# A change to a kernel

A Trainium2 kernel in raw Bass. Each change is traced through the code before it is run; then its result is given, and at the end why.

## The inputs

From the reference program:

~~~python
D_MODEL = 2048
BATCH = 1
SEQ = 512
DEPTH = 1
GRID_W = 64
ROPE_THETA = 10000.0
Q_BLOCK = 128
EPS = 1e-6
HEAD_DIM = 128
HA = 8
HKV = 2
G_A = HA // HKV
HB = 8
QK_NOPE = 128
QK_ROPE = 64
V_DIM = 128
KV_RANK = 512
QK_B = QK_NOPE + QK_ROPE
W_QA = HA * HEAD_DIM
W_KA = HKV * HEAD_DIM
W_VA = HKV * HEAD_DIM
W_QB = HB * QK_B
W_CKV = KV_RANK
W_KPE = QK_ROPE
W_IN = W_QA + W_KA + W_VA + W_QB + W_CKV + W_KPE
MIX_A = HA * HEAD_DIM
MIX_B = HB * V_DIM
MIX_W = MIX_A + MIX_B
D_FF = 4 * D_MODEL
N_MOD = 6
kernel_name = "hybrid_gqa_mla_axialrope_block"
_drawn_inputs = setup_inputs
def setup_inputs(seed: int = 0) -> dict:
    key = jax.random.key(seed)
    ks = jax.random.split(key, 20)
    f = jnp.float32
    def w(k, shape, fan_in):
        return jax.random.normal(k, shape, f) * (fan_in ** -0.5)
    def gain(k, shape):
        return 1.0 + 0.05 * jax.random.normal(k, shape, f)
    L = DEPTH
    return {
        "x": jax.random.normal(ks[0], (BATCH, SEQ, D_MODEL), f),
        "c": jax.random.normal(ks[1], (BATCH, D_MODEL), f),
        "w_ada": w(ks[2], (L, D_MODEL, N_MOD * D_MODEL), D_MODEL),
        "b_ada": 0.02 * jax.random.normal(ks[3], (L, N_MOD * D_MODEL), f),
        "g_pre_attn": gain(ks[4], (L, D_MODEL)),
        "w_in": w(ks[5], (L, D_MODEL, W_IN), D_MODEL),
        "g_q_a": gain(ks[6], (L, HEAD_DIM)),
        "g_k_a": gain(ks[7], (L, HEAD_DIM)),
        "g_ckv": gain(ks[8], (L, KV_RANK)),
        "w_kv_b": w(ks[9], (L, KV_RANK, HB * (QK_NOPE + V_DIM)), KV_RANK),
        "g_out_a": gain(ks[10], (L, MIX_A)),
        "g_out_b": gain(ks[11], (L, MIX_B)),
        "w_out": w(ks[12], (L, MIX_W, D_MODEL), MIX_W),
        "g_post_attn": gain(ks[13], (L, D_MODEL)),
        "g_pre_mlp": gain(ks[14], (L, D_MODEL)),
        "w_mlp_in": w(ks[15], (L, D_MODEL, D_FF), D_MODEL),
        "w_mlp_out": w(ks[16], (L, D_FF, D_MODEL), D_FF),
        "g_post_mlp": gain(ks[17], (L, D_MODEL)),
    }
def setup_inputs(seed=0):
    import zlib
    import numpy as np
    out = dict(_drawn_inputs(seed))
    spreads = {}
    factors = {'g_pre_attn': 7.518,
     'g_q_a': 8.0,
     'g_k_a': 8.0,
     'g_ckv': 3.505,
     'g_out_a': 3.224,
     'g_out_b': 3.352}
    for name, (base, spread) in spreads.items():
        noise = np.random.default_rng([zlib.crc32(name.encode()), seed]).standard_normal(out[name].shape)
        drawn = base * np.exp(spread * noise) if base else spread * noise
        out[name] = __import__('jax').numpy.asarray(drawn.astype(out[name].dtype))
    for name, factor in factors.items():
        out[name] = (out[name] * factor).astype(out[name].dtype)
    return out
~~~

## The kernel

This version passes the check below. Parts that the changes do not touch are left out, as marked.

~~~python
import math
from contextlib import ExitStack
import numpy as np
import concourse.bass as bass
from concourse import mybir
F32, F32R = mybir.dt.float32, mybir.dt.float32r
ACT, ALU, AX = mybir.ActivationFunctionType, mybir.AluOpType, mybir.AxisListType
P = 128
T = 512
NT = T // P
D = 2048
KD = D // P
COLS = 512
NB = D // COLS
QROWS = 2
RING = 4
# ... lines 17 to 27 left out
UNITS_D = KD // QROWS
X_BANKS = 4
TURN_BANK = (4, 5, 7, 4)
START_RING, PROJ_RING = 2 * RING, 6
HALF = 2 * COLS
# ... lines 33 to 46 left out
    after = [u for u, w in w_after(c).items() if w == i][0]
# ... lines 48 to 66 left out
MLP_N = UP_UNITS
GATE_AFTER = (6, 8, 14, 15)
GATE_N = len(GATE_AFTER)
MLP_RAW_N = MLP_N + GATE_N
# ... lines 71 to 78 stand in the diff
DN_W = MLP_W + MLP_N * GROUPS
DN_UNITS = 2 * SLOTS
PRODUCTS = (("11", 0), ("12", 1), ("11", 2), ("22", 3), ("e", 4), ("21", 6), ("21", 5))
# ... lines 82 to 85 left out
class At:
# ... lines 87 to 92 left out
    def count(self, times=1, more=0, each=1):
        fixed = times * (self.const // each) + more
        return fixed if self.i is None else self.i * (times * self.per // each) + fixed
# ... lines 96 to 107 left out
        self.engine, self.sem, self.n, self.loop = engine, sem, 0, 0
# ... lines 109 to 117 left out
def build(nc, a, out, x1_dram, y_dram):
    with ExitStack() as ctx:
# ... lines 120 to 122 left out
        def sb(name, kb, shape, dtype=F32):
            size = int(np.prod(shape)) * 4
            assert int(kb * KB) + size <= 53000 * 4, name
            return nc.alloc_sbuf_tensor_at(name, [P] + list(shape), dtype, offset=base + int(kb * KB))
# ... lines 127 to 132 left out
        ident = small("ident", [P])
# ... lines 134 to 136 left out
        bias = small("bias", [6 * KD])
# ... lines 138 to 144 left out
        gsc_m = small("gsc_m", [KD])
        shf_m = small("shf_m", [KD])
        stat = small("stat", [NT, 4])
        stat_v = small("stat_v", [NT, 4])
        stat_s = small("stat_s", [NT, 4])
        rstd = small("rstd", [NT, 4])
# ... lines 151 to 156 left out
        hi = [sb(f"hi{i}", 20 + 4 * i, [QROWS, COLS], F32R) for i in range(RING)]
        lo = [sb(f"lo{i}", 36 + 4 * i, [QROWS, COLS], F32R) for i in range(RING)]
# ... lines 159 to 170 left out
        h2_hi, h2_lo = sb("h2_hi", 52, [KD, T], F32R), sb("h2_lo", 84, [KD, T], F32R)
# ... lines 172 to 174 left out
        z_tok = sb("z_tok", 116, [NT, D])
# ... lines 176 to 179 left out
        ckv = sb("ckv", 172, [KR, T])
        sq = sb("sq", 152, [T])
        sq_sum = sb("sq_sum", 148, [2, T])
        x_res = sb("x_res", 148, [NT, D])
        start_acc = [sb(f"start_acc{i}", at, [COLS]) for i, at in enumerate((188, 190, 192, 202, 148, 150, 152, 154))]
        sum_at = lambda s, q: start_acc[(4 if s >= 2 else 0) + 2 * (s % 2) + q]
        q_park = sb("q_park", 156, [4, T])
        mod_acc = [sb(f"mod_acc{i}", at, [HALF]) for i, at in enumerate((180, 152, 180, 180))]
# ... lines 188 to 191 left out
        tab_t = sb("tab_t", 190, [2, T])
        tok = sb("tok", 194, [NT, COLS])
        vec_rows = sb("vec_rows", 194, [2, P])
        h_f32 = [sb(f"h_f32_{i}", 194 + 2 * i, [T]) for i in range(4)]
        tmp = [sb(f"tmp{i}", 202 + 2 * i, [COLS]) for i in range(2)]
        c_hi, c_lo = sb("c_hi", 186, [KR, T], F32R), sb("c_lo", 148, [KR, T], F32R)
        pt_hi, pt_lo = sb("pt_hi", 186, [NT, T], F32R), sb("pt_lo", 194, [NT, T], F32R)
        ga_acc = sb("ga_acc", 202, [2, COLS])
        gm_acc = sb("gm_acc", 180, [D])
        part = sb("part", 188, [NT, COLS])
# ... lines 202 to 207 stand in the diff
        acc = [sb(f"acc{i}", (76, 84, 92, 100, 108, 132, 140)[i], [2, 2, COLS]) for i in range(SLOTS)]
        y_use = [sb(f"y_use{k}", (168, 196, 52, 60, 68, 124, 116)[k], [PAIRS, 2, HALF_T], F32R) for k in range(SLOTS)]
        old = [4 + 4 * ((MLP_RAW_END + k) % RING) for k in range(RING)]
        halves_at = lambda name, at: [sb(f"{name}_{h}", at[h], [2, COLS]) for h in range(2)]
# ... lines 212 to 216 left out
        x1_back = [sb(f"x1_back{t}", (188, 76, 92, 108)[t], [D]) for t in range(NT)]
        z_last = sb("z_last", 68, [NT, COLS])
        sq_junk = sb("sq_junk", 204, [COLS])
        psum = ctx.enter_context(nc.psum_tensor("bank", [P, 8, COLS], F32))
        bank = [psum[:, i, :] for i in range(8)]
        sets = (bank[0:4], bank[4:8])
        w_ada = a["w_ada"].rearrange("l (u q p) n -> (l u) p q n", q=QROWS, p=P)
        w_ada_k = a["w_ada"].rearrange("l (k p) n -> (l k) p n", p=P)
        w_ada_m = a["w_ada"].rearrange("l (k p) (m d) -> (l k) p m d", p=P, m=6)
        w_in = a["w_in"].rearrange("l (u q p) n -> (l u) p q n", q=QROWS, p=P)
        w_in4 = a["w_in"].rearrange("l (u q p) n -> (l u) p q n", q=4, p=P)
        w_kv = a["w_kv_b"].rearrange("l (u q p) (h e) -> (l u) p q h e", q=QROWS, p=P, h=HEADS)
# ... lines 229 to 235 left out
        x1_d = x1_dram.rearrange("(t p) d -> t p d", p=P)
# ... lines 237 to 240 left out
        raw_used, hi_ready, w_used = sems("raw_used hi_ready w_used")
# ... lines 242 to 260 left out
        o_hi_done, o_ready, a_out, b_tile, b_sum, z_done, row_done = sems("o_hi_done o_ready a_out b_tile b_sum z_done row_done")
        ga_summed, ga_reduced, comb_ready, rows_landed = sems("ga_summed ga_reduced comb_ready rows_landed")
        gm_reduced, gm_copied, comb_m_ready = sems("gm_reduced gm_copied comb_m_ready")
        res_landed, x1_var, x1_sqrt, x1_ready, x1_sq, x1_rstd, xn_rest = sems("res_landed x1_var x1_sqrt x1_ready x1_sq x1_rstd xn_rest")
        xn_ready, xn_turned, x1_saved = sems("xn_ready xn_turned x1_saved")
        h2_mid, h2_hi_done, h2_ready = sems("h2_mid h2_hi_done h2_ready")
# ... lines 267 to 275 left out
        q_b = a["w_in"].rearrange("l (u q p) n -> (l u) p q n", q=QROWS, p=P)[:, :, :, 1536:3072].rearrange(
            "u p q (h e) -> u p q h e", h=HEADS)
        Q_B = 1536
        q_cols = lambda h: slice(Q_B + 192 * h, Q_B + 192 * h + P)
# ... lines 280 to 286 left out
        def bias_row(b, j):
            return {1: 0, 2: UNITS_D, 3: UNITS_D + 4}[b] + j
        flat_rows = lambda x: x.rearrange("p a n -> p (a n)")
# ... lines 290 to 295 stand in the diff
        def at_out(n, j):
            r = 3 * j if j < 4 else 2 * j + 4
            if isinstance(n, int):
                return At(OUT_RAW + OUT_RAW_N * n + r), At(OUT_W + OUT_W_N * n + j)
            return At(OUT_RAW + r, n, OUT_RAW_N), At(OUT_W + j, n, OUT_W_N)
        def at_mlp(g, j):
            before = sum(u < j for u in GATE_AFTER)
            if not isinstance(g, int):
                return At(MLP_RAW_FIRST + before + j, g, MLP_RAW_N), At(MLP_W + j, g, MLP_N)
            if g == 0:
                return At(MLP_RAW + 2 * before + j), At(MLP_W + j)
            if g == GROUPS - 1:
                return At(MLP_RAW_LAST + j), At(MLP_W + MLP_N * g + j)
            return At(MLP_RAW_FIRST + MLP_RAW_N * g + before + j), At(MLP_W + MLP_N * g + j)
        def gate_units(g, j):
# ... lines 311 to 313 left out
            r = at_mlp(g, j)[0]
# ... lines 315 to 339 left out
        def _(sp):
            def load(at, source, n=COLS * QROWS, shape=None):
                if at.i is not None or at.const >= at.depth:
                    sp.wait_ge(raw_used, at.count(1, 1 - at.depth))
# ... lines 344 to 359 left out
            sp.dma_start(ident[:], a["ident"]).then_inc(const_landed, 16)
            def start_weights(c, i):
# ... lines 362 to 369 left out
                sp.wait_ge(raw_used, at.count(1, 1 - at.depth))
                if at.const < 2 * START_RING:
                    sp.wait_ge(row_summed, at.const - START_RING + 1)
                for to, width, cols in parts:
                    dst = raw[at.slot()][:].rearrange("p q n -> p (q n)")[:, to:to + 4 * width].rearrange("p (q n) -> p q n", q=4)
                    sp.dma_start(dst, w_in4[c % NB, :, :, cols]).then_inc(raw_landed[at.slot()], 16)
# ... lines 376 to 388 left out
            for b in range(1, PROJ_BLOCKS + 1):
                for j in range(UNITS_D):
                    at = raw_at(b, j)
                    if PROJ[b] == "rot":
                        sp.wait_ge(raw_used, at.count(1, 1 - RING))
# ... lines 394 to 409 left out
            for j in range(KV_UNITS):
                at = At(KV_RAW + 2 * j)
                sp.wait_ge(raw_used, at.count(1, 1 - RING))
                blk, u = j // 2, j % 2
                for q in range(QROWS):
                    src = w_kv[u, :, q, 4 * (blk % 2):4 * (blk % 2) + 4, P * (blk // 2):P * (blk // 2) + P]
# ... lines 416 to 439 left out
            def weights(g, np, blk, halves=(0, 1), free=lambda: None):
                n = 2 * np + (blk in ("12", "22"))
                src = [w_dn[1 if blk[0] == "2" else 0, :, bass.ds(g * PAIRS + 2 * h, 2), n * COLS:(n + 1) * COLS] for h in halves]
# ... lines 443 to 445 left out
            def values(g, k, free=lambda: None):
                dst = y_use[k][:].rearrange("p j m n -> p (j m n)").bitcast(F32)
                src = y_dram[g, k] if isinstance(g, int) else y_dram[bass.ds(g, 1), k].rearrange("g p j n -> (g p) j n")
# ... lines 449 to 514 left out
            for t in range(NT):
                for first, blocks in ((0, 2), (2, 2)) if t < NT - 1 else ((0, 2), (2, 1), (3, 1)):
                    sp.wait_ge(out_ready, 4 * t + first + blocks)
                    cols = slice(first * COLS, (first + blocks) * COLS)
# ... lines 519 to 540 left out
        def _(act):
            def split_hi(r, w, pairs=None):
                wait_raw(act, r)
                if w.i is not None or w.const >= RING:
                    act.wait_ge(w_used, w.count(1, 1 - RING))
                for dst, src in (pairs or [(hi[w.slot()][:], raw[r.slot()][:])]):
                    ins = nc.scalar.activation(dst, src, ACT.Copy)
                ins.then_inc(hi_ready, 1)
# ... lines 549 to 560 left out
            def x_copies(t):
                for kk in range(NT):
                    act.wait_ge(x_turned, NT * t + kk + 1)
                    src = bank[(NT * t + kk) % X_BANKS][:].rearrange("p (k n) -> p k n", k=4)
# ... lines 565 to 570 left out
            def start_w_hi(c, i):
                at, w = StartAt(start_w(c, i)), At(start_n(c, i))
                flat = lambda x: x[:].rearrange("p q n -> p (q n)")
                dst, src = flat(hi[w.slot()]), flat(raw[at.slot()])
# ... lines 575 to 658 left out
            def turned_copy(b):
                for n in range(TURNS[b]):
                    act.wait_ge(turned, TURNS_SUM[b] + n + 1)
                    src = sets[b % 2][n][:]
# ... lines 663 to 733 left out
            act.wait_ge(w_used, KV_W + 6)
# ... lines 735 to 742 left out
            def exp(t, H):
                act.wait_ge(nb_ready, H * 4 + (t + 1))
                nc.scalar.activation(prob[:, t, :], bank[t][:], ACT.Exp, bias=top[:, t:t + 1], accum_out=total[:, t:t + 1]).then_inc(exp_done, 1)
            def normalise(t, H):
                act.wait_ge(rt_ready, H * 2 + (t + 1))
                nc.scalar.activation(prob[:, t, :], prob[:, t, :], ACT.Copy, scale=rtotal[:, t:t + 1]).then_inc(p_act_ready, 1)
            def head_out(H):
                nc.scalar.activation(flat(q_o[:, bass.ds(H - 1, 1), :]), bank[6][:], ACT.Copy)
            def head_squares(H):
                act.wait_ge(sq_ready, H - 1)
                nc.scalar.activation(sq[:], bank[6][:], ACT.Square).then_inc(o_done, 1)
            def turned_hi(t, H):
                act.wait_ge(p_turned, H * 4 + (t + 1))
                nc.scalar.activation(pt_hi[:, :, t * P:(t + 1) * P], bank[TURN_BANK[t]][:].rearrange("p (c n) -> p c n", c=NT), ACT.Copy).then_inc(pt_hi_done, 1)
            def o_high(i):
                k = O_ORDER[i]
                nc.scalar.activation(o_hi[:, k, :], q_o[:, k, :], ACT.Copy, scale=gains[:, 3 * KD + k:3 * KD + k + 1]).then_inc(o_hi_done, 1)
# ... lines 760 to 814 left out
            def a_part(n):
                act.wait_ge(r_ready, 1)
                if isinstance(n, int):
                    act.wait_ge(w_used, OUT_W + OUT_W_N * n + 4)
                else:
                    act.wait_ge(w_used, n * OUT_W_N + (OUT_W + 4))
                act.wait_ge(z_done, n * 4)
                for t in range(NT):
                    nc.scalar.activation(part[:, t, :], bank[t][:], ACT.Copy, scale=r_out[:, 1, t:t + 1]).then_inc(a_out, 1)
            def square(n, t):
                act.wait_ge(z_done, n * 4 + (t + 1))
                dst = row_sq[:, t, bass.ds(n, 1)]
                nc.scalar.activation(part[:, t, :], part[:, t, :], ACT.Square, accum_out=dst).then_inc(row_done, 1)
            with act.Fori(0, NB - 1) as n:
                out_his(n, range(4, 8))
                a_part(n)
                for j in range(4):
                    split_hi(at_out(n, j)[0].plus(OUT_RAW_N), at_out(n, j)[1].plus(OUT_W_N))
                for t in range(NT):
                    square(n, t)
                act.wait_ge(row_done, n * 4 + 4)
            out_his(NB - 1, range(4, 8))
            a_part(NB - 1)
            def root(count, t, c):
                act.wait_ge(x1_var, count)
                nc.scalar.activation(stat_s[:, t, c:c + 1], stat_v[:, t, c:c + 1], ACT.Sqrt).then_inc(x1_sqrt, 1)
            def square_last(t):
                act.wait_ge(b_sum, (NB - 1) * 4 + t + 1)
                if t == 0:
                    act.wait_ge(mod_read, MODS + 4)
                if t >= 2:
                    act.wait_ge(row_done, (NB - 1) * 4 + t - 1)
# ... lines 847 to 852 stand in the diff
                    root(2 * t, t - 1, 1)
                root(2 * t + 1, t, 0)
# ... lines 855 to 884 stand in the diff
                    if not isinstance(g, int) or g * FCH + 4 * f + c >= 2:
                        act.wait_ge(y_done, g * FCH + (4 * f + c - 1))
                    nc.scalar.activation(tmp_u[m][:], sets[f][c][:], ACT.Relu).then_inc(relu_done, 1)
            def pair_hi(g, f, pr):
# ... lines 889 to 894 left out
                if isinstance(g, int) and g == LAST:
                    nc.scalar.activation(y_out[pr][:, 0:2, 0, :], y_mix[:, 0:2, :], ACT.Copy)
                    nc.scalar.activation(y_out[pr][:, 2:4, 0, :], y_mix[:, SLOTS - 1:SLOTS + 1, :], ACT.Copy).then_inc(y_hi_done, 1)
                else:
                    nc.scalar.activation(y_out[pr][:, :, 0, :], y_mix[:, 1:SLOTS + 1, :], ACT.Copy).then_inc(y_hi_done, 1)
            def after_up(g, f, step):
                if step == 0:
                    relu_pair(g, f, 0)
                elif step == 1:
# ... lines 904 to 907 left out
            def mlp_group(g, first=False, last=False):
                for j in range(FIRST_SPLIT if first else 0, MLP_N):
                    r, w = at_mlp(g, j)
                    split_hi(r, w)
                    if 3 <= j < 6 and not first:
                        if j == 3:
                            act.wait_ge(w_used, w.count(1, 1 - 4))
                        after_up(g - 1, 1, j - 3)
                    if UNITS_D + 3 <= j < UNITS_D + 6:
                        if j == UNITS_D + 3:
                            act.wait_ge(w_used, w.count(1, 1 - 4))
                        after_up(g, 0, j - UNITS_D - 3)
                    if last and j == UNITS_D + 1:
                        act.wait_ge(gm_reduced, 1)
                        for n in range(NB):
                            nc.scalar.activation(gm_acc[:, n * COLS:(n + 1) * COLS], sets[1][n][:], ACT.Copy).then_inc(gm_copied, 1)
            def unit_hi(g, np, u):
                i, h = divmod(u, 2)
                w, blk = at_dn(g, np, u), PRODUCTS[i][0]
                act.wait_ge(w_used, w.count(1, 1 - RING))
# ... lines 928 to 931 left out
                nc.scalar.activation(hi[w.slot()][:], weight(np, i, h)[:], ACT.Copy).then_inc(hi_ready, 1)
            def last_hi(j):
                w = At(LAST_W + j)
                act.wait_ge(w_used, w.count(1, 1 - RING))
                act.wait_ge(last_landed[j % LAST_RING], 16 * (j // LAST_RING + 1))
                nc.scalar.activation(hi[w.slot()][:], last_w[j % LAST_RING][:], ACT.Copy).then_inc(hi_ready, 1)
            def final_square(n, t):
# ... lines 939 to 941 left out
                nc.scalar.activation(sq_junk[:], last_at(n, t), ACT.Square, accum_out=row_sq[:, t, n:n + 1]).then_inc(y_sq, 1)
# ... lines 943 to 945 left out
            act.wait_ge(x1_saved, 16 * NT)
# ... lines 947 to 971 left out
        def _(dve):
            own = Chain(dve, dve_own)
            tt, ts, stt = nc.vector.tensor_tensor, nc.vector.tensor_scalar, nc.vector.scalar_tensor_tensor
            def split_lo(r, w, pairs=None):
                dve.wait_ge(hi_ready, w.count(1, 1))
                for dst, src, high in (pairs or [(lo[w.slot()][:], raw[r.slot()][:], hi[w.slot()][:])]):
                    ins = tt(dst, src, high.bitcast(F32), ALU.subtract)
                ins.then_inc(raw_used, 1)
            def modulate(at, j, acc):
                wait_raw(dve, at)
                for q in range(QROWS):
# ... lines 983 to 988 left out
                    if q == QROWS - 1:
                        ins.then_inc(raw_used, 1)
                        dve.wait_ge(raw_used, at.count(1, 1))
                    else:
                        own.step(ins)
            def modulate_wide(at, k, acc, first):
# ... lines 995 to 1001 left out
                ins.then_inc(raw_used, 1)
# ... lines 1003 to 1050 left out
            def columns(c):
                dve.wait_ge(mod_reduced, c + 1)
                src, cb = bank[7][:, 4 * (c % 2):4 * (c % 2) + 4] if c else psum[:, 4:8, 0], c % NB
# ... lines 1054 to 1061 left out
            def start_w_lo(c, i):
                at, w = StartAt(start_w(c, i)), At(start_n(c, i))
                flat = lambda x: x[:].rearrange("p q n -> p (q n)")
                dst, src, high = flat(lo[w.slot()]), flat(raw[at.slot()]), flat(hi[w.slot()])
# ... lines 1066 to 1401 left out
            def sum_tile(n, t):
                dve.wait_ge(a_out, n * 4 + (t + 1))
                stt(part[:, t, :], bank[4 + t][:], r_out[:, 0, t:t + 1], part[:, t, :], ALU.mult, ALU.add).then_inc(b_sum, 1)
            def gate_tile(n, t):
                dve.wait_ge(b_sum, n * 4 + (t + 1))
                tt(z_tok[:, t, bass.ds(n * COLS, COLS)], part[:, t, :], comb[:], ALU.mult).then_inc(z_done, 1)
            def b_part(n):
                dve.wait_ge(w_used, n * OUT_W_N + (OUT_W + OUT_W_N))
# ... lines 1410 to 1423 left out
            tt(shf_m[:, 8:16], bank[1][:, 0:8], bias[:, SH_M // P + 8:SH_M // P + KD], ALU.add).then_inc(mod_read, 1)
            def x1_variance(t):
                dve.wait_ge(x1_sq, 2 * t + 2)
                own.step(tt(stat[:, t, 1:2], stat[:, t, 1:2], stat[:, t, 2:3], ALU.add))
                ts(stat_v[:, t, 1:2], stat[:, t, 1:2], 1.0 / D, EPS, ALU.mult, ALU.add).then_inc(x1_var, 1)
            def x1_factor(t):
                dve.wait_ge(x1_sqrt, 2 * t + 2)
                nc.vector.reciprocal(rstd[:, t, 1:2], stat_s[:, t, 1:2]).then_inc(x1_rstd, 1)
            def z_variance(t):
                dve.wait_ge(row_done, (NB - 1) * 4 + t + 1)
                own.step(nc.vector.tensor_reduce(stat[:, t, 0:1], row_sq[:, t, :], AX.X, ALU.add))
                ts(stat_v[:, t, 0:1], stat[:, t, 0:1], 1.0 / D, EPS, ALU.mult, ALU.add).then_inc(x1_var, 1)
            def residual(t):
                dve.wait_ge(x1_sqrt, 2 * t + 1)
                own.step(nc.vector.reciprocal(rstd[:, t, 0:1], stat_s[:, t, 0:1]))
                dve.wait_ge(res_landed, 16 * NT)
# ... lines 1440 to 1476 stand in the diff
                    dve.wait_ge(y_ready, n)
                for m in range(2):
                    c = 2 * pr + m
# ... lines 1480 to 1486 left out
                tt(s1, a21, a22, ALU.add).then_inc(y_mixed, 1)
                tt(s3, a11, a21, ALU.subtract).then_inc(y_mixed, 1)
                dve.wait_ge(y_mixed, pair_count(g, f, pr, 4, 1))
                tt(s2, s1, a11, ALU.subtract).then_inc(y_mixed, 1)
                dve.wait_ge(y_mixed, pair_count(g, f, pr, 4, 3))
                tt(s4, a12, s2, ALU.subtract).then_inc(y_mixed, 1)
            def pair_lo(g, f, pr):
                dve.wait_ge(y_hi_done, pair_count(g, f, pr, 1, 1))
                if isinstance(g, int) and g == LAST:
                    tt(y_out[pr][:, 0:2, 1, :], y_mix[:, 0:2, :], y_out[pr][:, 0:2, 0, :].bitcast(F32), ALU.subtract)
                    tt(y_out[pr][:, 2:4, 1, :], y_mix[:, SLOTS - 1:SLOTS + 1, :], y_out[pr][:, 2:4, 0, :].bitcast(F32), ALU.subtract).then_inc(y_ready, 1)
                    return
                tt(y_out[pr][:, :, 1, :], y_mix[:, 1:SLOTS + 1, :], y_out[pr][:, :, 0, :].bitcast(F32), ALU.subtract).then_inc(y_ready, 1)
# ... lines 1500 to 1521 left out
            def dn_group(g, np, first=False, after=lambda u: None):
                def unit_lo(u):
                    i, h = divmod(u, 2)
                    w = at_dn(g, np, u)
                    dve.wait_ge(hi_ready, w.count(1, 1))
                    tt(lo[w.slot()][:], weight(np, i, h)[:], hi[w.slot()][:].bitcast(F32), ALU.subtract).then_inc(dn_lo, 1)
# ... lines 1528 to 1579 left out
            def evict(g, np, i):
                dve.wait_ge(w_used, at_dn(g, np, 2 * i + 1).count(1, 1))
# ... lines 1582 to 1607 left out
            def gate(n):
                cols = gm_acc[:, n * COLS:(n + 1) * COLS].unsqueeze(1).broadcast_to([P, 2, COLS])
# ... lines 1610 to 1619 left out
            def last_tile_out(t):
# ... lines 1621 to 1627 left out
                for n in range(NB):
                    cols = slice(n * COLS, (n + 1) * COLS)
# ... lines 1630 to 1664 left out
        def _(pe):
# ... lines 1666 to 1681 left out
            def unit_columns(w, acc, act_hi, act_lo, k0, first, last):
                s = w.slot()
                for n in range(4):
                    for q in range(QROWS):
                        k = k0 + q
                        wh, wl = hi[s][:, q, n * P:(n + 1) * P], lo[s][:, q, n * P:(n + 1) * P]
# ... lines 1688 to 1723 left out
            def head_unit(cb, i, halfway=None):
                s = At(start_n(cb, i)).slot()
                pe.wait_ge(raw_used, start_w(cb, i) + 1)
                wh, wl = (x[s][:].rearrange("p q n -> p (q n)").rearrange("p (m k e) -> p m k e", m=2, k=4) for x in (hi, lo))
# ... lines 1728 to 1744 left out
            def rotary_unit(cb):
# ... lines 1746 to 1748 left out
                for kk in range(4):
                    k = 4 * cb + kk
                    for m in range(2):
                        wh, wl = (x[s][:].rearrange("p q n -> p (q n)")[:, m * COLS + kk * P:m * COLS + (kk + 1) * P] for x in (hi, lo))
# ... lines 1753 to 1896 left out
            def wait_out(n, j):
                pe.wait_ge(raw_used, at_out(n, j)[0].count(1, 1))
# ... lines 1899 to 1960 left out
            def sum_squares():
# ... lines 1962 to 1964 left out
                for g in range(2):
                    for t in range(NT):
                        c = 16 + 4 * g + t
                        tile = slice(t * P, (t + 1) * P)
# ... lines 1969 to 1972 left out
            def spread_ga(n):
                pe.wait_ge(a_out, n * 4 + 4)
                pe.wait_ge(ga_summed, n + 1)
                src = ga_acc[:, bass.ds(n & 1, 1), :].rearrange("p a n -> p (a n)") if not isinstance(n, int) else ga_acc[:, n & 1, :]
                mm(bank[0][:], ones[:], src, start=True, stop=True).then_inc(ga_reduced, 1)
            def out_block(n, first=False):
                for j in range(1 if first else 0, UNITS_D):
                    wait_out(n, j)
                    out_unit(n, j)
                    if j == 1 and first:
# ... lines 1983 to 1988 stand in the diff
            for j in range(4):
                wait_out(NB - 1, j)
                out_unit(NB - 1, j)
            for t in range(NT):
                for j in range(4, 8):
# ... lines 1994 to 1996 left out
                    for q in range(QROWS):
                        k = QROWS * out_rows(j) + q
                        xh, xl = o_hi[:, k, t * P:(t + 1) * P], o_lo[:, k, t * P:(t + 1) * P]
                        mm(bank[4 + t][:], xh, hi[s][:, q, :], start=j == 4 and q == 0, stop=False)
                        mm(bank[4 + t][:], xh, lo[s][:, q, :], start=False, stop=False)
                        ins = mm(bank[4 + t][:], xl, hi[s][:, q, :], start=False, stop=j == 7 and q == QROWS - 1)
                    if t == NT - 1:
# ... lines 2004 to 2009 stand in the diff
                    for n in range(8):
                        ins = mm(bank[1][:, n:n + 1], mod_acc[3][:, n * P:(n + 1) * P], ones[:, 0:1], start=True, stop=True)
# ... lines 2012 to 2045 stand in the diff
                    before(j)
                    pe.wait_ge(raw_used, r.count(1, 1))
                    if j == 0 and not (isinstance(g, int) and g == 0):
                        pe.wait_ge(y_done, g * FCH + (4 * f - 4))
                    unit_columns(w, sets[f], h2_hi, h2_lo, QROWS * j, j == 0, j == UNITS_D - 1)
            def dn_products(g, np):
                for i in range(SLOTS):
# ... lines 2053 to 2057 left out
                    for h in range(2):
# ... lines 2059 to 2061 left out
                        for m in range(2):
                            for q in range(QROWS):
                                j = 2 * h + q
                                yh, yl = (y_use[k][:, j, x, m * P:(m + 1) * P] for x in range(2))
                                mm(bank[b + m][:], yh, hi[s][:, q, :], start=j == 0, stop=False)
                                mm(bank[b + m][:], yh, lo[s][:, q, :], start=False, stop=False)
# ... lines 2068 to 2084 stand in the diff
                up_block(g, 1)
            def spread_gm(j):
                if j == UNITS_D - 2:
                    pe.wait_ge(y_done, (GROUPS - 1) * FCH)
# ... lines 2089 to 2091 left out
            up_block(GROUPS - 1, 0, spread_gm)
            pe.wait_ge(gm_copied, NB)
            up_block(GROUPS - 1, 1)
# ... lines 2095 to 2100 left out
            def last_products(n, j, t):
                s = At(LAST_W + n * PAIRS + j).slot()
                b = 4 * (1 - n % 2) + t
                for q in range(QROWS):
# ... lines 2105 to 2111 left out
            for n in range(NB - 1):
                pe.wait_ge(*((evicted, 2 * SLOTS * LAST - 2), (evicted, 2 * SLOTS * LAST), (last_evicted, 2))[n])
                for j in range(PAIRS):
# ... lines 2115 to 2117 left out
                    ins.then_inc(w_used, 1)
# ... lines 2119 to 2126 left out
        def _(pool):
# ... lines 2128 to 2134 left out
            def add_squares(H, grp):
# ... lines 2136 to 2138 left out
                tt(sq_sum[:, grp, :], sq_sum[:, grp, :], sq[:], ALU.add).then_inc(sq_ready, 1)
            cp = nc.gpsimd.tensor_copy
            flat = lambda x: x.rearrange("p a n -> p (a n)")
            def stage_q(grp, h, H):
# ... lines 2143 to 2146 left out
                src = flat(q_o[:, bass.ds(h + grp * HEADS, 1), :])
# ... lines 2148 to 2151 left out
            def stage_k(h):
                if h % 2 == 0:
                    for m in range(2):
                        src = q_rot[half_rows[m], h // 2, :]
# ... lines 2156 to 2159 left out
                tt(low, k_nope[:, h, :], high.bitcast(F32), ALU.subtract).then_inc(staged, 1)
            def stage_values(h):
# ... lines 2162 to 2164 left out
                tt(low, v_lat[:, :, h, :], high.bitcast(F32), ALU.subtract).then_inc(v_staged, 1)
# ... lines 2166 to 2186 left out
            for t in range(1, NT):
                pool.dma_start(x_res[:, t, :], x_d[t]).then_inc(res_landed, 16)
            pool.wait_ge(sq_reduced, 1)
            pool.dma_start(x_res[:, 0, :], x_d[0]).then_inc(res_landed, 16)
            for n in range(NB):
                if n:
# ... lines 2193 to 2198 stand in the diff
                    pool.wait_ge(y_saved, pair_count(g, f, pr, 16))
                j = 2 * f + pr
                dst = y_put[g, j] if isinstance(g, int) else y_put[bass.ds(g, 1), j].rearrange("g p k n -> (g p) k n")
# ... lines 2202 to 2209 left out
            for n in range(NB):
# ... lines 2211 to 2217 left out
                own.step(tt(dst, dst, rows[:, 0, :], ALU.add))
# ... lines 2219 to 2221 left out
def kernel(**inputs):
# ... lines 2223 to 2229 left out
    x1_dram = nc.dram_tensor("x1_dram", (T, D), F32, kind="Internal").ap()
    y_dram = nc.dram_tensor("y_dram", (GROUPS, SLOTS, P, PAIRS, T), F32, kind="Internal").ap()
# ... lines 2232 to 2234 left out
def tables():
    f = np.float32
    row, col = (np.arange(T) // 64).astype(f), (np.arange(T) % 64).astype(f)
    def angles(dim):
        half = dim // 2
# ... lines 2240 to 2252 left out
~~~

## The check

Each version is built for the chip and then run in the instruction-level simulator with its race detector on. The run must end, and the outputs must be finite and agree with the reference within bounds. A version can fail by a data race, a semaphore race, a deadlock, NaN or inf, wrong values, a read of memory that it has not written, or a refusal by the build. The simulator fills memory that was never written with NaN and refuses most reads of bytes that still belong to an earlier tile. The race detector takes semaphore waits and drains, with what follows from them, as order. Queue order serves between TensorE's matmuls and transposes, except in the row-tile case below; on another engine it does not order a compute instruction's write after an earlier compute instruction's read, whatever the distance. It also counts as data races, when nothing orders them, two engines on one PSUM bank and 32-partition quadrant, reads included; two matmuls from different row tiles of one tiling mode into one bank and quadrant; and two Pool instructions in which different Q7 cores both read or both write the same 16 partitions, the cores being counted from each operand's start partition. A wait on an engine's compute instruction covers its earlier compute instructions. Most reads of SBUF or PSUM bytes last written under another tensor's name are refused, padding included.

## Change 1, to the kernel above

~~~diff
--- before.py
+++ after.py
@@ -71,8 +71,10 @@
 MLP_RAW_FIRST = MLP_RAW - MLP_RAW_N + MLP_N + 2 * GATE_N
 MLP_RAW_LAST = MLP_RAW_FIRST + MLP_RAW_N * (GROUPS - 1)
 MLP_RAW_END = MLP_RAW_LAST + MLP_N
-FIRST_AFTER = {3: [1], 7: [2, 3], 11: [4, 5]}
 FIRST_SPLIT = 6
+FIRST_K = KD // 2
+TURNED = [(k, half) for half in range(2) for k in range(FIRST_K)] + [(k, None) for k in range(FIRST_K, KD)]
+TURNED_N = len(TURNED)
 PAIRS = FCH // 2
 HALF_T = T // 2
 SLOTS = 7
@@ -202,6 +204,7 @@
         comb = sb("comb", 196, [COLS])
         rows = sb("rows", 198, [2, COLS])
         h2_f32 = [sb(f"h2_f32_{i}", 188 + 2 * i, [T]) for i in range(4)]
+        h2_half = [sb(f"h2_half_{i}", 188 + i, [HALF_T]) for i in range(4)]
         y_mix = sb("y_mix", 116, [SLOTS + 1, HALF_T])
         y_out = [sb(f"y_out{i}", 124 + 14 * i, [SLOTS, 2, HALF_T], F32R) for i in range(2)]
         tmp_u = [sb(f"tmp_u{i}", 176 + 2 * i, [T]) for i in range(2)]
@@ -290,6 +293,12 @@
         half_rows = (slice(0, ROPE_B), slice(ROPE_B, P))
         qr_hi_at = lambda pair, m: qr_stack[half_rows[m], pair % 2, m, :]
         qr_lo_at = lambda pair, m: qr_stack[half_rows[1 - m], pair % 2, m, :]
+        def turned_at(i):
+            k, half = TURNED[i]
+            if half is None:
+                return k, slice(0, T), bank[4 + i % 4][:], h2_f32[i % 4][:]
+            cols = slice(half * HALF_T, (half + 1) * HALF_T)
+            return k, cols, bank[4 + i % FIRST_K // 2][:, i % 2 * HALF_T:(i % 2 + 1) * HALF_T], h2_half[i % 4][:]
         block = ctx.enter_context(nc.Block())
         O_ORDER = [*range(KD // 2, KD), *range(KD // 2)]
         out_rows = lambda j: (j + UNITS_D // 2) % UNITS_D
@@ -847,6 +856,26 @@
                 nc.scalar.activation(bank[2 + t % 2][:], part[:, t, :], ACT.Square, accum_out=row_sq[:, t, NB - 1:NB]).then_inc(row_done, 1)
             def scale_x1(t, cols, ready):
                 nc.scalar.activation(z_tok[:, t, cols], x_res[:, t, cols], ACT.Copy, scale=rstd[:, t, 1:2]).then_inc(ready, 1)
+            def x1_square(t, half):
+                act.wait_ge(x1_ready, 2 * t + half + 1)
+                cols = slice(half * HALF, (half + 1) * HALF)
+                nc.scalar.activation(z_tok[:, t, cols], x_res[:, t, cols], ACT.Square, accum_out=stat[:, t, 1 + half:2 + half]).then_inc(x1_sq, 1)
+                if half:
+                    act.dma_start(x1_d[t], x_res[:, t, :]).then_inc(x1_saved, 16)
+            def h2_high(i):
+                k, cols, src, mid = turned_at(i)
+                dst, g, b = h2_hi[:, k, cols], gsc_m[:, k:k + 1], shf_m[:, k:k + 1]
+                if i % 2 == 0:
+                    act.wait_ge(xn_turned, i + 1)
+                    if i >= 2 * FIRST_K:
+                        act.wait_ge(h2_ready, max(2 * FIRST_K, i - 3))
+                    elif i >= 4:
+                        act.wait_ge(h2_ready, i - 3)
+                    nc.scalar.activation(dst, src, ACT.Identity, scale=g, bias=b).then_inc(h2_hi_done, 1)
+                    nc.scalar.activation(mid, src, ACT.Identity, scale=g, bias=b).then_inc(h2_mid, 1)
+                else:
+                    act.wait_ge(h2_mid, i + 1)
+                    nc.scalar.activation(dst, mid, ACT.Copy).then_inc(h2_hi_done, 1)
             for t in range(NT):
                 square_last(t)
                 if t:
@@ -855,30 +884,28 @@
                 if t:
                     act.wait_ge(x1_rstd, t)
                     scale_x1(t - 1, slice(0, COLS), xn_ready)
-                    if t < NT - 1:
-                        scale_x1(t - 1, slice(COLS, D), xn_rest)
-                    else:
-                        split_hi(*at_mlp(0, 0))
-                for half in range(2):
-                    act.wait_ge(x1_ready, 2 * t + half + 1)
-                    cols = slice(half * HALF, (half + 1) * HALF)
-                    nc.scalar.activation(z_tok[:, t, cols], x_res[:, t, cols], ACT.Square, accum_out=stat[:, t, 1 + half:2 + half]).then_inc(x1_sq, 1)
-                act.dma_start(x1_d[t], x_res[:, t, :]).then_inc(x1_saved, 16)
+                if t == 2:
+                    split_hi(*at_mlp(0, 0))
+                if t == 3:
+                    split_hi(*at_mlp(0, 1))
+                    h2_high(2)
+                    h2_high(3)
+                x1_square(t, 0)
+                if t == 2:
+                    h2_high(0)
+                x1_square(t, 1)
+                if t == 2:
+                    h2_high(1)
+            split_hi(*at_mlp(0, 2))
             root(2 * NT, NT - 1, 1)
-            scale_x1(NT - 2, slice(COLS, D), xn_rest)
-            for k in range(KD):
-                if k % 2 == 0:
-                    src, g, b = bank[4 + k % 4][:], gsc_m[:, k:k + 1], shf_m[:, k:k + 1]
-                    act.wait_ge(xn_turned, k + 1)
-                    if k >= 4:
-                        act.wait_ge(h2_ready, k - 3)
-                    nc.scalar.activation(h2_f32[k % 4][:], src, ACT.Identity, scale=g, bias=b)
-                    nc.scalar.activation(h2_hi[:, k, :], src, ACT.Identity, scale=g, bias=b).then_inc(h2_hi_done, 1)
-                else:
-                    act.wait_ge(h2_mid, k // 2 + 1)
-                    nc.scalar.activation(h2_hi[:, k, :], h2_f32[k % 4][:], ACT.Copy).then_inc(h2_hi_done, 1)
-                for j in FIRST_AFTER.get(k, ()):
-                    split_hi(*at_mlp(0, j))
+            for i in range(4, 2 * FIRST_K):
+                h2_high(i)
+                if i == 5:
+                    split_hi(*at_mlp(0, 3))
+            for i in range(2 * FIRST_K, TURNED_N):
+                h2_high(i)
+                if i in (2 * FIRST_K + 1, 2 * FIRST_K + 5):
+                    split_hi(*at_mlp(0, 4 + (i - 2 * FIRST_K) // 4))
             def relu_pair(g, f, pr):
                 for m in range(2):
                     c = 2 * pr + m
@@ -1440,37 +1467,54 @@
                 for half in range(2):
                     cols = slice(half * HALF, (half + 1) * HALF)
                     stt(x_res[:, t, cols], z_tok[:, t, cols], rstd[:, t, 0:1], x_res[:, t, cols], ALU.mult, ALU.add).then_inc(x1_ready, 1)
+            def h2_middle(i):
+                k, _, src, mid = turned_at(i)
+                dve.wait_ge(xn_turned, i + 1)
+                if i >= 4:
+                    dve.wait_ge(h2_hi_done, i - 3)
+                dve.wait_ge(h2_mid, i)
+                ts(mid, src, gsc_m[:, k:k + 1], shf_m[:, k:k + 1], ALU.mult, ALU.add).then_inc(h2_mid, 1)
+            def h2_low(i):
+                k, cols, _, mid = turned_at(i)
+                dve.wait_ge(h2_mid, i + 1)
+                dve.wait_ge(h2_hi_done, i + 1)
+                tt(h2_lo[:, k, cols], mid, h2_hi[:, k, cols].bitcast(F32), ALU.subtract).then_inc(h2_ready, 1)
+            def h2_two(i):
+                h2_middle(i + 1)
+                h2_low(i)
+                h2_low(i + 1)
             for t in range(NT):
                 if t < NT - 1:
                     dve.wait_ge(b_tile, t + 1)
                 else:
+                    split_lo(*at_mlp(0, 0))
+                    h2_two(0)
                     dve.wait_ge(w_used, MLP_W)
                 sum_tile(NB - 1, t)
                 gate_tile(NB - 1, t)
                 if t:
                     x1_variance(t - 1)
+                if t == NT - 1:
+                    split_lo(*at_mlp(0, 1))
                 z_variance(t)
                 if t:
                     x1_factor(t - 1)
+                if t == NT - 1:
+                    h2_two(2)
                 residual(t)
-            split_lo(*at_mlp(0, 0))
+            split_lo(*at_mlp(0, 2))
             x1_variance(NT - 1)
+            h2_two(4)
             x1_factor(NT - 1)
             dve.wait_ge(x1_rstd, NT)
-            for cols, ready in ((slice(0, COLS), xn_ready), (slice(COLS, D), xn_rest)):
-                ts(z_tok[:, NT - 1, cols], x_res[:, NT - 1, cols], rstd[:, NT - 1, 1:2], None, ALU.mult).then_inc(ready, 1)
-            for k in range(KD):
-                if k % 2 == 0:
-                    dve.wait_ge(xn_turned, k + 2)
-                    k1 = k + 1
-                    ts(h2_f32[k1 % 4][:], bank[4 + k1 % 4][:], gsc_m[:, k1:k1 + 1], shf_m[:, k1:k1 + 1],
-                       ALU.mult, ALU.add).then_inc(h2_mid, 1)
-                else:
-                    dve.wait_ge(h2_mid, k // 2 + 1)
-                dve.wait_ge(h2_hi_done, k + 1)
-                tt(h2_lo[:, k, :], h2_f32[k % 4][:], h2_hi[:, k, :].bitcast(F32), ALU.subtract).then_inc(h2_ready, 1)
-                for j in FIRST_AFTER.get(k, ()):
-                    split_lo(*at_mlp(0, j))
+            ts(z_tok[:, NT - 1, 0:COLS], x_res[:, NT - 1, 0:COLS], rstd[:, NT - 1, 1:2], None, ALU.mult).then_inc(xn_ready, 1)
+            split_lo(*at_mlp(0, 3))
+            h2_two(6)
+            ts(z_tok[:, NT - 1, COLS:D], x_res[:, NT - 1, COLS:D], rstd[:, NT - 1, 1:2], None, ALU.mult).then_inc(xn_rest, 1)
+            for i in range(FIRST_K, TURNED_N, 2):
+                h2_two(i)
+                if i in (2 * FIRST_K, 2 * FIRST_K + 4):
+                    split_lo(*at_mlp(0, 4 + (i - 2 * FIRST_K) // 4))
             def mix_pair(g, f, pr):
                 n = pair_count(g, f, pr)
                 if not isinstance(g, int) or g * PAIRS + 2 * f + pr:
@@ -1983,6 +2027,13 @@
                         sum_squares()
                     if j == 6:
                         spread_ga(n)
+            def turn_x1(i):
+                k, half = TURNED[i]
+                _, _, dst, _ = turned_at(i)
+                tiles = range(NT) if half is None else (2 * half, 2 * half + 1)
+                for m, t in enumerate(tiles):
+                    ins = nc.tensor.transpose(dst[:, m * P:(m + 1) * P], z_tok[:, t, k * P:(k + 1) * P], ident[:])
+                ins.then_inc(xn_turned, 1)
             out_block(0, first=True)
             with pe.Fori(1, NB - 1) as n:
                 out_block(n)
@@ -2004,6 +2055,11 @@
                         ins.then_inc(w_used, 1)
                     elif j == 7:
                         ins.then_inc(b_tile, 1)
+                    if t == NT - 1 and j == 6:
+                        pe.wait_ge(xn_ready, 2)
+                        pe.wait_ge(b_sum, 4 * (NB - 1) + 2)
+                        for i in range(4):
+                            turn_x1(i)
                 if t == 0:
                     spread_ga(NB - 1)
                     pe.wait_ge(mod_summed, MODS + 4)
@@ -2012,34 +2068,23 @@
                     ins.then_inc(mod_reduced, 1)
             pe.wait_ge(comb_ready, NB)
             pe.wait_ge(mod_read, MODS + 4)
-            def turn_x1(k, t, out_bank):
-                return nc.tensor.transpose(out_bank[:, t * P:(t + 1) * P], z_tok[:, t, k * P:(k + 1) * P], ident[:])
-            pe.wait_ge(b_sum, 4 * NB)
-            for t in range(NT):
-                pe.wait_ge(xn_ready, t + 1)
-                for k in range(4):
-                    ins = turn_x1(k, t, bank[4 + k])
-                    if t == NT - 1:
-                        ins.then_inc(xn_turned, 1)
-            pe.wait_ge(row_done, 4 * NB)
-            def first_columns():
-                w = at_mlp(0, 0)[1]
+            def first_columns(half, j):
+                r, w = at_mlp(0, j)
                 s = w.slot()
-                pe.wait_ge(raw_used, at_mlp(0, 0)[0].count(1, 1))
-                pe.wait_ge(h2_hi_done, 1)
-                for n in range(4):
-                    mm(bank[n][:], hi[s][:, 0, n * P:(n + 1) * P], h2_hi[:, 0, :], start=True, stop=False)
-                    mm(bank[n][:], lo[s][:, 0, n * P:(n + 1) * P], h2_hi[:, 0, :], start=False, stop=False)
-                pe.wait_ge(h2_ready, 1)
-                for n in range(4):
-                    mm(bank[n][:], hi[s][:, 0, n * P:(n + 1) * P], h2_lo[:, 0, :], start=False, stop=False)
-                pe.wait_ge(h2_ready, 2)
-                for n in range(4):
-                    wh, wl = hi[s][:, 1, n * P:(n + 1) * P], lo[s][:, 1, n * P:(n + 1) * P]
-                    mm(bank[n][:], wh, h2_hi[:, 1, :], start=False, stop=False)
-                    mm(bank[n][:], wh, h2_lo[:, 1, :], start=False, stop=False)
-                    ins = mm(bank[n][:], wl, h2_hi[:, 1, :], start=False, stop=False)
-                ins.then_inc(w_used, 1)
+                cols = slice(half * HALF_T, (half + 1) * HALF_T)
+                pe.wait_ge(raw_used, r.count(1, 1))
+                for q in range(QROWS):
+                    k = QROWS * j + q
+                    i = FIRST_K * half + k
+                    pe.wait_ge(h2_hi_done, i + 1)
+                    for n in range(4):
+                        mm(bank[n][:, cols], hi[s][:, q, n * P:(n + 1) * P], h2_hi[:, k, cols], start=k == 0, stop=False)
+                        mm(bank[n][:, cols], lo[s][:, q, n * P:(n + 1) * P], h2_hi[:, k, cols], start=False, stop=False)
+                    pe.wait_ge(h2_ready, i + 1)
+                    for n in range(4):
+                        ins = mm(bank[n][:, cols], hi[s][:, q, n * P:(n + 1) * P], h2_lo[:, k, cols], start=False, stop=False)
+                if half:
+                    ins.then_inc(w_used, 1)
             def up_block(g, f, before=lambda j: None, rest=range(UNITS_D)):
                 for j in rest:
                     r, w = at_mlp(g, f * UNITS_D + j)
@@ -2068,17 +2113,35 @@
                                 ins = mm(bank[b + m][:], yl, hi[s][:, q, :], start=False, stop=j == PAIRS - 1)
                         ins.then_inc(w_used, 1)
             def before_first(j):
-                if j in (1, 3, 5):
-                    pe.wait_ge(h2_ready, 2 * j + 2)
-                    pe.wait_ge(xn_rest, NT)
-                    for k in range(2 * j + 2, 2 * j + 6):
-                        for t in range(NT):
-                            ins = turn_x1(k, t, bank[4 + k % 4])
-                        ins.then_inc(xn_turned, 1)
-                pe.wait_ge(h2_ready, 2 * j + 2)
-            first_columns()
-            up_block(0, 0, before_first, range(1, UNITS_D))
-            pe.wait_ge(h2_ready, KD)
+                if j == 5:
+                    for i in range(2 * FIRST_K + 4, TURNED_N):
+                        pe.wait_ge(h2_ready, i - 3)
+                        turn_x1(i)
+                pe.wait_ge(h2_ready, FIRST_K + 2 * j + 2)
+            pe.wait_ge(b_sum, 4 * NB)
+            pe.wait_ge(xn_rest, 2)
+            for i in range(4, FIRST_K):
+                turn_x1(i)
+            pe.wait_ge(row_done, 4 * NB)
+            first_columns(0, 0)
+            first_columns(0, 1)
+            first_columns(0, 2)
+            pe.wait_ge(xn_ready, NT)
+            for i in range(FIRST_K, FIRST_K + 4):
+                turn_x1(i)
+            first_columns(0, 3)
+            pe.wait_ge(h2_ready, FIRST_K)
+            pe.wait_ge(xn_rest, NT)
+            for i in range(FIRST_K + 4, 2 * FIRST_K):
+                turn_x1(i)
+            for j in range(FIRST_K // QROWS):
+                first_columns(1, j)
+                if j == 2:
+                    for i in range(2 * FIRST_K, 2 * FIRST_K + 4):
+                        pe.wait_ge(h2_ready, FIRST_K + 2 * (i - 2 * FIRST_K) + 2)
+                        turn_x1(i)
+            up_block(0, 0, before_first, range(FIRST_K // QROWS, UNITS_D))
+            pe.wait_ge(h2_ready, TURNED_N)
             up_block(0, 1)
             with pe.Fori(1, GROUPS - 1) as g:
                 up_block(g, 0)
@@ -2193,6 +2256,9 @@
                     pool.wait_ge(comb_ready, n)
                 pool.dma_start(rows[:, 0, :], b_rows[:, GT_A + n * COLS:GT_A + (n + 1) * COLS].partition_broadcast(P)[:, 0, :]).then_inc(rows_landed, 16)
                 pool.dma_start(rows[:, 1, :], a["g_post_attn"][:, n * COLS:(n + 1) * COLS].partition_broadcast(P)[:, 0, :]).then_inc(rows_landed, 16)
+            for t in range(NT - 1):
+                pool.wait_ge(x1_rstd, t + 1)
+                nc.gpsimd.tensor_scalar(z_tok[:, t, COLS:D], x_res[:, t, COLS:D], rstd[:, t, 1:2], None, ALU.mult).then_inc(xn_rest, 1)
             def save_pair(g, f, pr):
                 pool.wait_ge(y_ready, pair_count(g, f, pr, 1, 1))
                 if not isinstance(g, int) or g * PAIRS + 2 * f + pr:
~~~

### Trace

1. The hunks in order.
 - Constants: `FIRST_AFTER` goes. `FIRST_K` = 8. `TURNED` holds 24 entries: i=0..7 are k=0..7 half 0, i=8..15 are k=0..7 half 1, i=16..23 are k=8..15 whole.
 - `h2_half`: four 1 KiB tiles at 188..192.
 - `turned_at`: maps i to k, columns, PSUM slice in banks 4..7, and middle tile.
 - ACT: `x1_square`, `h2_high`, and the t loop with `split_hi` moved earlier; semaphores `xn_turned`, `h2_hi_done`, `h2_mid`, `h2_ready`.
 - DVE: `h2_middle`, `h2_low`, `h2_two`, and `split_lo` moved into t=3.
 - PE: `turn_x1` moved; four transposes inside the last out block; `first_columns` by halves; new `before_first`.
 - Pool: scales `z_tok[:, t, COLS:D]` for t=0..2, increments `xn_rest`.

2. Do the new early writes land on live bytes? `h2_half` covers `part[:, 0, :]` (188..190) and `part[:, 1, :]` (190..192). ACT writes `h2_half[0]` after `x1_square(2, 0)` has waited `x1_ready` 5. DVE gives that after `gate_tile` of tiles 0 and 1 and after `z_variance` waited `row_done` for both. The reads of both engines are therefore behind the wait. This closes.

3. `h2_hi` (52..84) is now written before the last out unit. The definitions of `o_hi` and `o_lo` are left out, but if they share 52..116 the unit still pending is j=7, with `out_rows(7)` = 3, so k=6,7. The writes for i=0..3 touch rows k=0..3, whose matmuls came at j=4 and j=5, before the transposes that `xn_turned` counts. With equal row layout this closes; the exact offsets are not printed.

4. Do the early transposes read finished data? PE at t=3, j=6 waits `xn_ready` 2 and `b_sum` 14. Columns k*128 for k=0..3 lie in 0:512 of tiles 0 and 1, written by `scale_x1(0)` and `scale_x1(1)`. Banks 4 and 5 were read by `sum_tile` for t=0,1, which `b_sum` 14 covers. The wait can be met: DVE's t=2 trip needs `b_tile` 3 only, which PE issues before t=3. This closes.

5. Which banks do neighbouring i use? In `bank[4 + i % FIRST_K // 2]`, i=0 gives bank 4, columns 0:256; i=1 gives bank 4, columns 256:512; i=2,3 bank 5; i=4,5 bank 6; i=6,7 bank 7. One bank thus holds two separately signalled transposes.
 PE runs `for i in range(4): turn_x1(i)` with no wait between trips. `turn_x1(0)` raises `xn_turned` to 1, and the two transposes of i=1 then write bank 4 on all 128 partitions.

6. Does ACT's read of bank 4 wait for i=1? `h2_high(0)` has `act.wait_ge(xn_turned, i + 1)`, that is 1, then reads `bank[4][:, 0:256]` twice. A wait covers PE's earlier instructions, not the following one.
 Could an earlier ACT wait cover it? `split_hi(*at_mlp(0, 0))` needs `w_used` MLP_W-3, given at t=3, j=4, before the transposes. `x1_square(2, 0)` needs `x1_ready` 5, from DVE's t=2 trip, which needs only `b_tile` 3. In the other direction, PE waits on nothing ACT does after `h2_high(0)` before issuing `turn_x1(1)`.
 So ACT's read and PE's write share a bank and every quadrant with no order. Page "PSUM — Partial Sum Buffer" of the Trainium skill says that this raises a collision even at disjoint columns. The suspicion stands.

7. ACT against DVE on the same bank: `h2_middle(1)` waits `xn_turned` 2 and `h2_mid` 1, the latter following ACT's second read. That pair is ordered. The PE pair recurs at i=4: `h2_high(4)` waits `xn_turned` 5 and `h2_ready` 1, while `turn_x1(5)` writes bank 6. For i=2 it is covered, because `square_last(3)` waits `b_sum` 16, which follows `w_used` MLP_W from j=7, after `turn_x1(3)`.

8. The moved splits at t=3. DVE's order is `sum_tile`, `gate_tile`, `x1_variance(2)`, `split_lo(*at_mlp(0, 1))`, `z_variance(3)`. `x1_var` goes z0=1, v0=2, z1=3, v1=4, z2=5, v2=6, z3=7.
 ACT's order is `square_last(3)`, `root(6, 2, 1)`, `root(7, 3, 0)`, `scale_x1(2, ...)`, `split_hi(*at_mlp(0, 1))`. `root(7, 3, 0)` waits `x1_var` 7, which only `z_variance(3)` gives. DVE stands before that at `hi_ready` MLP_W+2, which only ACT's later `split_hi` gives. Neither queue passes a blocked wait, so this is a cycle: a real deadlock at t=3.

9. Which comes first in the run? `h2_high(0)` stands in ACT's t=2 trip. DVE's t=3 trip needs `h2_two(0)`, whose `h2_mid` 1 comes from `h2_high(0)`, before it can reach the blocked `split_lo`. The unordered bank 4 accesses are executed before the cycle can close.

10. Remaining places. `xn_rest` 2 can only be Pool's tiles 0 and 1, since DVE's increment follows `h2_two(6)`, which needs those transposes. `xn_ready` 4 needs all four tiles. Pool's `tensor_scalar` has SBUF operands only and follows `x1_rstd`, itself behind the squares that wrote `z_tok`. These close.

11. Weighing. Two faults stand on the printed lines. The bank 4 pair (PE `turn_x1(1)`, ACT `h2_high(0)`) is unordered on every schedule and is executed before the `x1_var` / `hi_ready` cycle of step 8. The deadlock is equally certain but later, and would be the report only if races were not raised as they are met. The forecast is a data race on a PSUM bank.

Verdict before the run: it fails with a data race (chance of passing: 3 in 100).

### Result

The version failed with a data race.

~~~text
PsumBankConflict: PSUM bank conflict (core 0): Activation READ(bank) and the earlier PE WRITE(bank) both use PSUM bank 4, partitions 0-31, and nothing orders them: the earlier instruction is PE instruction #3340 and engine Activation is only synchronized with PE instructions through #3338.
Prior Instruction I-9958 :  PE Matmult out=[dt.float32@bank_set+2432:[[4096, 128], [1, 128]]] in=[dt.float32@ident_49_set:[[128, 128], [1, 128]], dt.float32@z_tok_114_set+2176:[[8192, 128], [1, 128]]] start_tensor_calc=True stop_tensor_calc=True is_transpose=True tile_size=(128, 128) tile_position=(0, 0)  update:S[xn_turned]++1
Current Instruction I-2376 : ACT Activation wait:S[xn_turned]>=1 out=[dt.float32r@h2_hi_110_set:[[8192, 128], [1, 256]]] in=[dt.float32@bank_set+2048:[[4096, 128], [1, 256]], dt.float32@shf_m_63_set:[[16, 128], [1, 1]], dt.float32@gsc_m_62_set:[[16, 128], [1, 1]], 0] func=ActivationFunctionType.Identity  update:S[h2_hi_done]++1
~~~

## Trying a fix

Steps 5 and 6 found it: I-2376 is `h2_high(0)`, waiting `xn_turned` 1 (PE #3338); I-9958 (#3340) belongs to `turn_x1(1)`, in bank 4. Even half entries need both turns. Also mended: step 8's cycle, and half 1's `start`, which clears half 0's written bits.

~~~diff
--- before.py
+++ after.py
@@ -867,5 +867,5 @@
                 dst, g, b = h2_hi[:, k, cols], gsc_m[:, k:k + 1], shf_m[:, k:k + 1]
                 if i % 2 == 0:
-                    act.wait_ge(xn_turned, i + 1)
+                    act.wait_ge(xn_turned, i + 2 if i < 2 * FIRST_K else i + 1)
                     if i >= 2 * FIRST_K:
                         act.wait_ge(h2_ready, max(2 * FIRST_K, i - 3))
@@ -1495,10 +1495,9 @@
                 if t:
                     x1_variance(t - 1)
-                if t == NT - 1:
-                    split_lo(*at_mlp(0, 1))
                 z_variance(t)
                 if t:
                     x1_factor(t - 1)
                 if t == NT - 1:
+                    split_lo(*at_mlp(0, 1))
                     h2_two(2)
                 residual(t)
@@ -2079,5 +2078,5 @@
                     pe.wait_ge(h2_hi_done, i + 1)
                     for n in range(4):
-                        mm(bank[n][:, cols], hi[s][:, q, n * P:(n + 1) * P], h2_hi[:, k, cols], start=k == 0, stop=False)
+                        mm(bank[n][:, cols], hi[s][:, q, n * P:(n + 1) * P], h2_hi[:, k, cols], start=half == 0 and k == 0, stop=False)
                         mm(bank[n][:, cols], lo[s][:, q, n * P:(n + 1) * P], h2_hi[:, k, cols], start=False, stop=False)
                     pe.wait_ge(h2_ready, i + 1)
~~~

Half entries are turned in pairs, so the larger wait can always be met. `z_variance(3)` and `x1_factor(2)` now precede `split_lo(*at_mlp(0, 1))`, which frees ACT to reach its `split_hi`. One `start` per bank leaves half 1 to overwrite and half 0 to be added to by unit 4. The recounted waits close. The remaining risk is the left-out layout of `o_hi` and `o_lo` under the early `h2_hi` and `h2_lo` writes. Chance of passing: 80 in 100.

The patched version passed the check.

The run bears out the patch as a whole; it was not run on a chip. The wait cures the bank fault and keeps the banks and the split halves. It gives up ACT's read of an even half while PE turns the next one, a clash in any case. The moved `split_lo` and the changed `start` were not tested alone. The pass also answers the doubt about the left-out layout.

## Why change 1 failed

The rule, from the check and from "PSUM — Partial Sum Buffer" of the Trainium skill: one engine at a time per bank and 32-partition quadrant, disjoint columns included. Before the change each k had the bank `bank[4 + k % 4]` to itself, so a wait for `k + 1` was enough: the next k's transposes wrote another bank.

A chip would be harmed when the accesses overlap: the page measures a TensorE write against a ScalarE read as `PSUM_COLLISION`, status 1004, with colliding reads mostly wrong.

The trace in hindsight. The forecast was right. Steps 5 and 6 decided it, with the exact pair.

Step 1, "four transposes": four `turn_x1` calls make eight. Steps 4 and 6, DVE's t=2 trip needs `b_tile` 3 "only": it also waits, for example, `x1_sq` 4, `row_done` 15 and `x1_sqrt` 4 and 5; the conclusions stand.

Step 7, "recurs at i=4": on the waits it recurs at every even half entry from 4 to 14.

Step 11, "Two faults stand": three do. `start=k == 0` fires again for half 1 and clears the whole bank's bits, and `up_block` then overwrites half 0's sums. No run showed this alone; the patched version sets `start` for half 0 only.

Step 8's cycle is sound on paper and was not run; the patched version breaks it by placing `z_variance(t)` and `x1_factor(t - 1)` before the split. Both are needed, since ACT also waits `x1_rstd` 3, from `x1_factor(2)`, before its `split_hi`. Step 3 rested on left-out `o_hi` offsets; the patched version makes the same early writes and passed.

To carry over. When a change splits a PSUM bank into separately signalled halves, check that no other engine reads or writes one half while PE may still write the other, and that a second half's `start=True` does not clear the first half's open sum.
